# A change to a kernel

A Trainium2 kernel in Tile. Each change is traced through the code before it is run; then its result is given, and at the end why.

## The inputs

From the reference program:

~~~python
D_MODEL = 2048
BATCH = 1
SEQ = 256
DEPTH = 2
N_MIXERS = 2
N_MLSTM = (DEPTH + 1) // 2
N_GDN = DEPTH // 2
CHUNK = 64
EPS = 1e-6
ML_H = 4
ML_DV = D_MODEL // ML_H
ML_DQK = ML_DV // 2
GATE_SOFTCAP = 15.0
GK_H = 16
GV_H = 32
GD_K = 128
GD_V = 128
CONV_K = 4
MEM_LEN = 256
XA_H = 4
XA_DH = 128
D_FF = 4 * D_MODEL
ML_SPLITS = np.cumsum([ML_H * ML_DQK, ML_H * ML_DQK, ML_H * ML_DV, ML_H * ML_DV, ML_H]).tolist()
ML_IN = 2 * ML_H * ML_DQK + 2 * ML_H * ML_DV + 2 * ML_H
GDN_QKV = 2 * GK_H * GD_K + GV_H * GD_V
GDN_SPLITS = np.cumsum([GDN_QKV, GV_H * GD_V, GV_H]).tolist()
GDN_IN = GDN_QKV + GV_H * GD_V + 2 * GV_H
kernel_name = "hybrid_mlstm_gdn_memxattn_sandwich"
_drawn_inputs = setup_inputs
def setup_inputs(seed: int = 0) -> dict:
    key = jax.random.key(seed)
    ks = jax.random.split(key, 24)
    f32 = jnp.float32
    def nrm(k, shape, fan_in):
        return jax.random.normal(k, shape, f32) * (fan_in ** -0.5)
    def gain(k, shape):
        return 1.0 + 0.02 * jax.random.normal(k, shape, f32)
    dt = jnp.exp(jax.random.uniform(ks[20], (N_GDN, GV_H), f32) * (math.log(0.1) - math.log(0.001)) + math.log(0.001))
    return {
        "x": jax.random.normal(ks[0], (BATCH, SEQ, D_MODEL), f32),
        "mem": jax.random.normal(ks[1], (BATCH, MEM_LEN, D_MODEL), f32),
        "norm_g": gain(ks[2], (DEPTH, 6, D_MODEL)),
        "mem_norm_g": gain(ks[3], (D_MODEL,)),
        "w_mem_kv": nrm(ks[4], (D_MODEL, 2 * XA_H * XA_DH), D_MODEL),
        "w_xq": nrm(ks[5], (DEPTH, D_MODEL, XA_H * XA_DH), D_MODEL),
        "w_xo": nrm(ks[6], (DEPTH, XA_H * XA_DH, D_MODEL), XA_H * XA_DH),
        "w_up": nrm(ks[7], (DEPTH, D_MODEL, D_FF), D_MODEL),
        "w_down": nrm(ks[8], (DEPTH, D_FF, D_MODEL), D_FF),
        "mlstm_w_in": nrm(ks[9], (N_MLSTM, D_MODEL, ML_IN), D_MODEL),
        "mlstm_b_gates": jnp.concatenate([0.1 * jax.random.normal(ks[10], (N_MLSTM, ML_H), f32),
                                          3.0 + 3.0 * jax.random.uniform(ks[11], (N_MLSTM, ML_H), f32)], axis=-1),
        "mlstm_head_g": gain(ks[12], (N_MLSTM, ML_H * ML_DV)),
        "mlstm_w_out": nrm(ks[13], (N_MLSTM, ML_H * ML_DV, D_MODEL), ML_H * ML_DV),
        "gdn_w_in": nrm(ks[14], (N_GDN, D_MODEL, GDN_IN), D_MODEL),
        "gdn_conv_w": nrm(ks[15], (N_GDN, CONV_K, GDN_QKV), CONV_K),
        "gdn_a_log": jnp.log(jax.random.uniform(ks[16], (N_GDN, GV_H), f32, 1.0, 16.0)),
        "gdn_dt_bias": dt + jnp.log(-jnp.expm1(-dt)),
        "gdn_norm_g": gain(ks[17], (N_GDN, GD_V)),
        "gdn_w_out": nrm(ks[18], (N_GDN, GV_H * GD_V, D_MODEL), GV_H * GD_V),
    }
def setup_inputs(seed=0):
    import zlib
    import numpy as np
    out = dict(_drawn_inputs(seed))
    spreads = {}
    factors = {}
    for name, (base, spread) in spreads.items():
        noise = np.random.default_rng([zlib.crc32(name.encode()), seed]).standard_normal(out[name].shape)
        drawn = base * np.exp(spread * noise) if base else spread * noise
        out[name] = __import__('jax').numpy.asarray(drawn.astype(out[name].dtype))
    for name, factor in factors.items():
        out[name] = (out[name] * factor).astype(out[name].dtype)
    return out
~~~

## The kernel

This version passes the check below. Parts that the changes do not touch are left out, as marked.

~~~python
from contextlib import ExitStack
import concourse.bass as bass
from concourse import mybir
from concourse.masks import make_identity
from concourse._compat import with_exitstack
F32 = mybir.dt.float32
F32R = mybir.dt.float32r
AF = mybir.ActivationFunctionType
ALU = mybir.AluOpType
AX = mybir.AxisListType
PSUM = bass.MemoryType.PSUM
P = 128
T = 256
D = 2048
KB = D // P
UK = 4
UN = 512
EPS = 1e-6
ML_H, ML_DQK, ML_DV = 4, 256, 512
# ... lines 20 to 31 left out
class Weights:
    def __init__(self, tc, ctx, ahead, bufs):
        self.nc, self.tc = tc.nc, tc
        self.raw = ctx.enter_context(tc.tile_pool(name="wraw", bufs=bufs[0]))
        self.hi = ctx.enter_context(tc.tile_pool(name="whi", bufs=bufs[1]))
        self.lo = ctx.enter_context(tc.tile_pool(name="wlo", bufs=bufs[2]))
        self.plan, self.ready, self.ahead, self.done, self.taken = [], [], ahead, 0, 0
        self.first, self.splits, self.n_pair = 0, None, 0
    def add(self, key, w, k0, kn, n0, nn, tall=False):
        kk, un = (kn, P) if tall else (UK * P, UN)
        for n in range(n0, n0 + nn, un):
            w_n = min(un, n0 + nn - n)
            for k in range(k0, k0 + kn, kk):
                self.plan.append((key, w[k : min(k + kk, k0 + kn), n : n + w_n], None))
    def add_pair(self, key, w, k0, n0, parts, whole):
        src = w[k0 : k0 + 2 * P, n0 : n0 + 2 * UN]
        self.plan += [(key, src, (part, whole)) for part in parts]
# ... lines 49 to 52 left out
    def begin_pair(self, key, src, part, whole):
        nc, i = self.nc, self.done
        nf = 4 if part else 3
        if part == 0:
            self.n_pair += 1
            if whole:
                raw = self.rawp.tile([P, UK, UN], F32, tag=f"xs{self.n_pair % 2}", name=f"rawp{i}")
                rows_ = [raw[:, 0:2, :], raw[:, 2:4, :]]
            else:
                rows_ = [self.raw.tile([P, 2, UN], F32, tag="raw", name=f"raw{i}_{r}") for r in range(2)]
# ... lines 63 to 65 left out
        (rows_, raw), sums = self.rows, self.sums
        hi, lo = [], []
        def split():
            ht = self.hi.tile([P, UK, UN], F32R, tag="hi", name=f"hi{i}")
            lt = self.lo.tile([P, UK, UN], F32R, tag="lo", name=f"lo{i}")
# ... lines 71 to 80 left out
            t = self.tsum.tile([P, UK, UN], F32, tag="tsum", name=f"tsum{i}")
            sums.append(t)
# ... lines 83 to 94 left out
        self.ready.append((key, hi, lo, nf, UN))
        self.done += 1
        return [split]
    def begin(self, place=None):
# ... lines 99 to 101 left out
        key, src, part = self.plan[self.done]
        if part is not None:
            return self.begin_pair(key, src, *part)
        k, n = src.shape
        kb, i = k // P, self.done
        un = UN * UK // kb
        hi, lo, tiles, halves = [], [], [], []
        def take_tiles():
            if place:
                for j in range(kb):
                    for to, t in zip((hi, lo), place(j)):
                        to.append(t)
                return
            tiles.append(self.hi.tile([P, kb, un], F32R, tag="hi", name=f"hi{i}"))
            tiles.append(self.lo.tile([P, kb, un], F32R, tag="lo", name=f"lo{i}"))
# ... lines 117 to 119 left out
        for k0 in range(0, kb, hb):
            raw = self.raw.tile([P, hb, un], F32, tag="raw", name=f"raw{i}_{k0}")
# ... lines 122 to 142 left out
            halves.append(split)
        self.ready.append((key, hi, lo, kb, n))
        self.done += 1
        return halves
    def prefetch(self, n):
        while self.done < min(len(self.plan), self.taken + n):
            for half in self.begin():
                with self.tc.high_priority(offset=self.first):
                    ins = half()
                if self.splits is not None and ins:
                    self.splits.append(ins[1])
    def take(self, key, ahead=None):
        self.prefetch(ahead or self.ahead)
        k, hi, lo, kb, n = self.ready[self.taken]
        assert k == key, (k, key)
# ... lines 158 to 161 left out
def trunk(ctx: ExitStack, tc, x, mem, norm_g, mem_norm_g, w_mem_kv, w_xq, w_xo, w_up, w_down,
# ... lines 163 to 165 left out
    V, S, G, PE = nc.vector, nc.scalar, nc.gpsimd, nc.tensor
    const = ctx.enter_context(tc.tile_pool(name="const", bufs=1))
    ws = Weights(tc, ctx, ahead=3, bufs=(4, 3, 3))
    ws.rawp = const
    acts = ctx.enter_context(tc.tile_pool(name="acts", bufs=1))
    tmp = ctx.enter_context(tc.tile_pool(name="tmp", bufs=2))
    small = ctx.enter_context(tc.tile_pool(name="small", bufs=2))
    ps = ctx.enter_context(tc.tile_pool(name="ps", bufs=1, space=PSUM))
# ... lines 174 to 176 left out
    ws.add("q", w_in, 0, D - UK * P, 0, 512)
    ws.add("gates", w_in, 0, D, 6144, 8, tall=True)
    ws.add("q", w_in, D - UK * P, UK * P, 0, 512)
    v_parts = [(g, j, part) for g in range(2) for j in range(8) for part in range(2)]
    v_after = {}
    for f in range(4, KB):
        ws.add("qk", w_in, 0, D, f * P, P, tall=True)
        v_after[f] = [v_parts.pop(0) for _ in range((3, 3, 2)[(f - 4) % 3])]
# ... lines 185 to 217 left out
    ones = const.tile([P, P], F32, name="ones")
    G.memset(ones, 1.0)
# ... lines 220 to 234 left out
    rows = acts.tile([P, 4, P], F32, tag="h15", name="rows")
# ... lines 236 to 241 left out
    warmed = S.sqrt(warm, ones[:, 0:1])
# ... lines 243 to 246 left out
    def psum(name):
        return ps.tile([P, 512], F32, tag="ps", bufs=3, name=name)
    def acc(name):
        return ps.tile([P, 512], F32, tag="acc", bufs=5, name=name)
    def t256(name, bufs=4):
        return tmp.tile([P, T], F32, tag="t256", bufs=bufs, name=name)
    def feed(tok, c, h, gains, then=None, every=False):
        banks = [psum(f"ltp{kb}") for kb in range(c * 4, c * 4 + 4, 2)]
        for t in range(2):
            for i in range(4):
                PE.transpose(banks[i // 2][:, i % 2 * T + t * P : i % 2 * T + (t + 1) * P],
                             tok[:, t, i * P : (i + 1) * P], ident)
        v, avs = None, []
        for kb, p_ in zip(range(c * 4, c * 4 + 4, 2), banks):
            if then:
                then.pop(0)(v)
            for j in range(2):
                a, v = split_into(h[kb + j], p_[:, j * T : (j + 1) * T], gains(kb + j))
                avs.append((a, v))
        return avs if every else (a, v)
    class Rms:
        def __init__(self, name, n=4):
            self.ss, self.name, self.n = small.tile([P, 2, n], F32, tag=f"ss{n}{name}", name="ss" + name), name, n
        def add(self, src, t, c):
            if self.n == 4:
                junk = tmp.tile([P, 512], F32, tag="pair", bufs=3, name="junk")
            else:
                junk = acts.tile([P, 1024], F32, tag="y0", name="junk")
            return S.activation(junk, src, AF.Square, accum_out=self.ss[:, t, c : c + 1])
        def sums(self):
            r = small.tile([P, 2], F32, tag="s" + self.name, name="s" + self.name)
            V.tensor_reduce(r, self.ss, AX.X, ALU.add)
            return r
        def rstd(self):
            r = self.sums()
            rsqrt(r, r, 1.0 / D, eps_t)
            return r
    def split_into(dst, src, scale=None):
        if scale is None:
            a = S.copy(dst[:, 0:T], src)
            return a, V.tensor_tensor(dst[:, T:], src, dst[:, 0:T], ALU.subtract)
        a = S.activation(dst[:, 0:T], src, AF.Copy, scale=scale)
        return a, V.scalar_tensor_tensor(dst[:, T:], src, scale, dst[:, 0:T], ALU.mult, ALU.subtract)
    def add_square(sums, src, first, eng):
        if first:
            S.activation(sums, src, AF.Square)
        else:
            sq = t256("sq")
            S.activation(sq, src, AF.Square)
            eng.tensor_tensor(sums, sums, sq, ALU.add)
    def token_sums(parts, name):
        p_ = psum(name)
        for i, s_ in enumerate(parts):
            for t in range(2):
                PE.matmul(p_[:, 2 * t : 2 * t + 2], s_[:, t * P : (t + 1) * P], ones[:, 0:2], start=(i == 0 and t == 0),
                          stop=(i == len(parts) - 1), skip_group_check=True)
        return p_[:, 0:4:2]
    def rsqrt(dst, src, scale, bias):
        S.activation(dst, src, AF.Sqrt, bias=bias, scale=scale)
        V.reciprocal(dst, dst)
    def spread(dst, col0, col1):
        for t, c in enumerate((col0, col1)):
            PE.matmul(dst[:, t * P : (t + 1) * P], c.to_broadcast([P, P]), ident, start=True, stop=True)
    class Bank:
        def __init__(self, t, wide):
            self.t, self.wide = t, wide
    def extra_unit(tag, t0):
        def place(j):
            if not isinstance(tag, str):
                return [tag.tile([P, 384], F32R, name=f"xw{i}{j}") for i in range(2)]
            return [acts.tile([P, UN], F32R, tag=f"{tag}{t0 + 4 * i + j}", name=f"xw{tag}{i}{j}") for i in range(2)]
        return ws.begin(place)
    def prod_feat(key, srcs, n_fb, evac, wide=True, before=None, lead=None, apart=None, begun=None):
        nk = len(srcs)
        by_token = lambda ap, t: ap.rearrange("p (h t x) -> p h t x", h=2, t=2)[:, :, t, :]
        for c0 in range(0, n_fb, 4):
            nf = min(4, n_fb - c0)
            accs, k, last_t = None, 0, first_m if begun else None
            if lead and c0 == 0:
                accs = [acc(f"{key}{f}") for f in range(nf)]
                units = [ws.take(key, 1) for _ in range(2)]
                for t in range(2):
                    for i, (hi, lo, kb, n) in enumerate(units):
                        for j in (0, 2, 1, 3):
                            s_ = srcs[i * UK + j]
                            for f in range(nf):
                                PE.matmul(by_token(accs[f], t), hi[j][:, f * P : (f + 1) * P], by_token(s_, t),
                                          start=(t == 0 and i == 0 and j == 0), stop=False, skip_group_check=True)
                        for j in range(UK if t else 0):
                            for f in range(nf):
                                PE.matmul(accs[f][:, T:], lo[j][:, f * P : (f + 1) * P], srcs[i * UK + j][:, 0:T],
                                          start=False, stop=False, skip_group_check=True)
                        lead.between(t * 2 + i)
                k = 2 * UK
            while k < nk:
                if before:
                    before(k // UK)
                hi, lo, kb, n = ws.take(key, 1 if begun and k < 3 * UK else None)
                fw = min(P, n)
# ... lines 346 to 352 stand in the diff
                        for part in range(2):
                            for j in (j0, j0 + 1):
                                for f in range(nf):
                                    m = PE.matmul(accs[f][:, T if part else 0 :], (hi, lo)[part][j][:, f * P : (f + 1) * P],
                                                  srcs[k + j][:, 0 : T if part else 2 * T], start=(k + j + part == 0),
                                                  stop=False, skip_group_check=True)
                                    if last_t:
                                        behind(m, last_t)
                        if j0 == 0:
                            last_t = begun(k // UK, m)
                    order = []
                for f, j in order:
                    a, kk = accs[f], k + j
                    wh, wl = hi[j][:, f * P : f * P + fw], lo[j][:, f * P : f * P + fw]
                    if wide:
                        m = PE.matmul(a[:fw], wh, srcs[kk][:, :], start=(kk == 0), stop=False, skip_group_check=True)
                        if apart:
                            short = PE.matmul(psum("apart")[:, 0:P], ident, ones, start=True, stop=True)
                            behind(short, apart)
                            behind(m, short)
                            apart = None
                        PE.matmul(a[:fw, T:], wl, srcs[kk][:, 0:T], start=False, stop=(kk == nk - 1),
                                  skip_group_check=True)
                    else:
                        PE.matmul(a[:fw, 0:T], wh, srcs[kk][:, 0:T], start=(kk == 0), stop=False)
                        PE.matmul(a[:fw, 0:T], wh, srcs[kk][:, T:], start=False, stop=False)
                        PE.matmul(a[:fw, 0:T], wl, srcs[kk][:, 0:T], start=False, stop=(kk == nk - 1))
                k += kb
            for f in range(nf):
                evac(c0 + f, Bank(accs[f], wide))
    def prod_tall(key, srcs, n_fb, evac, ahead=None, then=None, wide=False):
        for f in range(n_fb):
            hi, lo, nk, n = ws.take(key, ahead)
            a = acc(f"{key}{f}")
            for k in range(nk):
                if wide:
                    PE.matmul(a, hi[k], srcs[k][:, :], start=(k == 0), stop=False, skip_group_check=True)
                    m = PE.matmul(a[:, T:], lo[k], srcs[k][:, 0:T], start=False, stop=(k == nk - 1),
                                  skip_group_check=True)
                    continue
                m = PE.matmul(a[:, 0:T], hi[k], srcs[k][:, 0:T], start=(k == 0), stop=False)
                for o in (then or {}).get(k, ()):
                    behind(m, o)
                PE.matmul(a[:, 0:T], hi[k], srcs[k][:, T:], start=False, stop=False)
                m = PE.matmul(a[:, 0:T], lo[k], srcs[k][:, 0:T], start=False, stop=(k == nk - 1))
            evac(f, Bank(a, wide))
        return m
    def prod_few(key, srcs):
        hi, _, nk, n = ws.take(key)
        a = acc(key)
        for k in range(nk):
            PE.matmul(a[: 2 * n], hi[k][:, : 2 * n], srcs[k][:, :], start=(k == 0), stop=(k == nk - 1))
        d = join(Bank(a, True), key, 2 * n)
        two = small.tile([2 * n, n], F32, tag="two" + key, bufs=1, name="two" + key)
        V.tensor_tensor(two, ident[: 2 * n, 0:n], ident[: 2 * n, n : 2 * n], ALU.add)
        p_ = psum(key + "p")
        for t in range(2):
            PE.matmul(p_[:, t * n : (t + 1) * n], d[: 2 * n, t * P : (t + 1) * P], two, start=True, stop=True)
        return p_[:, 0 : 2 * n].rearrange("p (t n) -> p t n", t=2)
    def prod_tok(key, srcs, n_ch, evac, after=None, post=None, start=None, free=None, split=False):
        nk = len(srcs)
        steps = [(c, k) for c in range(n_ch) for k in range(0, nk, UK)]
        accs, units, end = {}, {}, [None]
        def fetch(i):
            c, k = steps[i]
            if k == 0:
                if start:
                    start(c)
                for t in range(2):
                    accs[c, t] = acc(f"{key}{c}_{t}")
            units[i] = ws.take(key, 2 if i == 0 and nk == UK else None)
        def run(i, t, j0=0, j1=UK):
            c, k = steps[i]
            hi, lo, kb, n = units[i]
            a = accs[c, t]
            for j in range(j0, j1):
# ... lines 429 to 433 left out
        def done(i, t):
            c, k = steps[i]
            if k + UK == nk:
                evac(c, t, accs[c, t])
        pairs, i = [], 0
        while i < len(steps):
            two = i == len(steps) - 2 and (post or split)
            pairs.append((i, i + 1) if two else (i,))
            i += len(pairs[-1])
        for p_ in pairs:
# ... lines 444 to 454 left out
            if post and last:
# ... lines 456 to 458 left out
                if nk > UK:
                    for half in post.units.pop():
                        half()
                    post.units.append(ws.begin())
                post.units.append(ws.begin())
            for t in range(2):
                for i in p_:
                    if t and i == p_[-1] and last and post:
                        run(i, t, 0, UK // 2)
                        post.ahead()
                        run(i, t, UK // 2)
# ... lines 470 to 472 left out
            if after:
                for i in p_:
                    after(steps[i][1] // UK)
# ... lines 476 to 510 left out
    def new_h(n=KB):
        return [acts.tile([P, 2 * T], F32R, tag=f"h{k}", name=f"h{k}") for k in range(n)]
    def new_u(n=KB):
        return [acts.tile([P, 2 * T], F32R, tag=f"u{k}", name=f"u{k}") for k in range(n)]
    def spread_sb(r, name):
        p_ = psum(name)
        spread(p_, r[:, 0:1], r[:, 1:2])
        b = acts.tile([P, T], F32, tag="rb", bufs=2, name="rb")
        S.copy(b, p_[:, 0:T])
        return b
    class Scales:
# ... lines 522 to 524 left out
        def tok(self):
            if "tok" not in self.made:
                self.made["tok"] = self.rstd()
            return self.made["tok"]
        @property
        def row(self):
            if "row" not in self.made:
                self.made["row"] = spread_sb(self.tok, self.name + "_rb")
            return self.made["row"]
    class Post:
        def __init__(self, l, s, nxt, bias=None, warm=False, early=False, y=None):
            self.l, self.s, self.nxt, self.bias, self.g, self.r = l, s, nxt, bias, {}, {}
            self.warm, self.added, self.last_a, self.last_v, self.first = warm, None, None, None, None
            self.y = y or [acts.tile([P, 2, 512], F32, tag=f"y{c}", name=f"y{c}") for c in range(4)]
# ... lines 539 to 542 left out
        def load_gain(self, ch):
            if self.early:
                self.g[ch] = acts.tile([P, 512], F32, tag=f"u{12 + ch}", name=f"g{ch}")
            else:
                self.g[ch] = tmp.tile([P, 512], F32, tag="gain", name=f"g{ch}")
            src = norm_g[self.l : self.l + 1, self.s, ch * 512 : (ch + 1) * 512]
            (nc.gpsimd if self.early else nc.sync).dma_start(self.g[ch], src.to_broadcast([P, 512]))
# ... lines 550 to 552 left out
        def take(self, ch, t, a, plus=False):
# ... lines 554 to 565 left out
            if ch == 3:
                r = self.r[t] = small.tile([P, 1], F32, tag=f"rpost{t}", name="rpost")
                S.activation(r, self.rms.ss[:, t, 3:4], AF.Sqrt, bias=self.pre[t], scale=1.0 / D)
                self.invert = lambda: V.reciprocal(r, r)
# ... lines 570 to 599 left out
        def half(self, ch, t):
            banks = [psum(f"lth{ch}") for _ in range(2)]
            for i in (0, 2, 1, 3):
                PE.transpose(banks[i // 2][:, i % 2 * P : (i % 2 + 1) * P], xk[ch][:, t, i * P : (i + 1) * P], ident)
            for i in (0, 2, 1, 3):
                kb = ch * 4 + i
                if t == 0:
                    self.h[kb] = acts.tile([P, 2 * T], F32R, tag=f"h{kb}", name=f"h{kb}")
# ... lines 608 to 611 left out
        def both(self, ch):
            self.h[ch * 4 : ch * 4 + 4] = [acts.tile([P, 2 * T], F32R, tag=f"h{kb}", name=f"h{kb}")
# ... lines 614 to 671 left out
    mtok = [acts.tile([P, 2, 512], F32, tag=f"y{c}", name=f"mtok{c}") for c in range(4)]
# ... lines 673 to 675 left out
    def squares(rms, tok, c, after):
        for t in range(2):
            behind(rms.add(tok[c][:, t, :], t, c), after)
# ... lines 679 to 689 left out
    small_d(bg, mlstm_b_gates[0:1].to_broadcast([P, 8]))
    def warm_up(n, other=None):
        for _ in range(n):
            m = PE.matmul(idle[:, 0:P], ident, ones, start=True, stop=True)
# ... lines 694 to 698 left out
    cps = psum("cps")
    behind(PE.transpose(cps[:, 0:KB], mrows, ident[:KB, :KB]), warmed)
    V.tensor_copy(cols[:, COL_MEM : COL_MEM + KB], cps[:, 0:KB])
    def columns(i0, i1):
        cps = psum("cps")
# ... lines 704 to 706 left out
    mh, h0 = new_u(), new_h(15)
# ... lines 708 to 717 left out
    def mem_chunk(c, other=None):
        banks = [psum(f"mtp{c}") for _ in range(2)]
# ... lines 720 to 725 left out
        for i in range(4):
            k = c * 4 + i
            chain(*split_into(mh[k], banks[i % 2][:, i // 2 * T : (i // 2 + 1) * T], cols[:, COL_MEM + k : COL_MEM + k + 1]))
            if i % 2:
                chain(*first.pop(0)())
                splits.append(last[1])
# ... lines 732 to 748 left out
    h0 += [acts.tile([P, 2 * T], F32R, tag="h15", name="h15")]
# ... lines 750 to 757 left out
    def h_forms(h):
# ... lines 759 to 763 left out
        s_ = tmp.tile([P, 4, P], F32, tag="gain", name="ssum")
        if j < 4:
            hl = acts.tile([P, 2, 4, P], F32R, tag=f"y{j}", name=f"s{j}")
            h_, l_ = hl[:, 0], hl[:, 1]
        else:
            h_, l_ = (acts.tile([P, 4, P], F32R, tag=f"u{2 * j + i}", name=f"s{j}_{i}") for i in range(2))
# ... lines 770 to 775 left out
        forms.append((h_, l_))
# ... lines 777 to 781 left out
    def ev_vm(c, t, a):
        if t == 0:
            rm.append(mrms.rstd())
# ... lines 785 to 788 left out
    V.tensor_tensor(kmT, kmT, rm_b[:, None, :].to_broadcast([P, XA_H, T]), ALU.mult)
# ... lines 790 to 793 left out
    def x_rest(c):
        if todo:
            k, t = todo.pop(0)
            xrms.add(xk[k][:, t, :], t, k)
    def mlstm(sc, h, rms, before):
        rs = Scales(rms.rstd, "ml")
        qk = [acts.tile([P, 2, T], F32, tag=f"u{f}", name=f"qk{f}") for f in range(8)]
        def ev_qk(f, s_, a):
            d, h_ = qk[f][:, s_, :], t256("h_qk")
            with tc.high_priority(offset=URGENT):
                S.copy(d, a[:, 0:T])
                S.copy(h_, a[:, T:])
            return nc.gpsimd.dma_start(d, h_, accum_op=ALU.add)
        vs = {}
        def keep_v(g, banks, part):
            if part == 0:
                vs.update((2 * g + i, sc.tile([P, 2, 512], F32, tag="v", bufs=4, name="v")) for i in range(2))
                vs["m"] = [tmp.tile([P, 512], F32, tag="pair", bufs=3, name=f"m{i}") for i in (1, 6, 7)]
            (c11, c21), (c12, c22) = ([vs[2 * g + i][:, t, :] for t in range(2)] for i in range(2))
            m1, m6, m7 = vs["m"]
            to = (m1, c11, c12, c22, m6, m7, c21)
            for i in ((0, 1, 2), (3, 4, 5, 6))[part]:
                vs["last"] = S.activation(to[i], banks[i], AF.Copy, scale=-1.0 if i == 6 else 1.0)
            if part:
                for d, a in ((m6, m1), (c11, m1), (m7, m6), (c12, m6), (c12, c22), (c22, m7), (c21, m7)):
                    if g:
                        V.tensor_tensor(d, d, a, ALU.add)
                    else:
                        rest.append((d, a))
        rest = []
        block = lambda k, t: (h[k][:, t * P : (t + 1) * P], h[k][:, T + t * P : T + (t + 1) * P])
        form = lambda i, j: tuple(s_[:, i, :] for s_ in forms[j])
        raw_gates = []
        def first_q(n):
            before(n)
            if n > 1:
                h_forms(h)
            if n == 3:
                raw_gates.append(prod_few("gates", h))
        prod_feat("q", h, 4, lambda f, b: ev_qk(f, 0, b.t), before=first_q)
        gz = small.tile([P, 2, 8], F32, tag="gz", name="gz")
        p_ = raw_gates.pop()
        for t in range(2):
            V.scalar_tensor_tensor(gz[:, t, :], p_[:, t, :], rs.tok[:, t : t + 1], bg, ALU.mult, ALU.add)
        th = small.tile([P, 2, 8], F32, tag="gz2", name="th")
        S.activation(th, gz, AF.Tanh, scale=1.0 / CAP)
        ig, e, u, um, lf = (small.tile([P, 2, 4], F32, tag=f"mg{i}", name=f"mg{i}") for i in range(5))
        V.tensor_scalar(ig, th[:, :, 0:4], CAP, None, ALU.mult)
        S.activation(e, th[:, :, 4:8], AF.Exp, scale=-CAP)
        V.tensor_scalar(u, e, 1.0, None, ALU.add)
        V.tensor_scalar(um, u, -1.0, None, ALU.add)
        V.reciprocal(um, um)
        S.activation(lf, u, AF.Ln)
        V.tensor_tensor(lf, lf, e, ALU.mult)
        V.scalar_tensor_tensor(lf, lf, -1.0, um, ALU.mult, ALU.mult)
        for f in range(4, KB):
            hi, lo, nk, _ = ws.take("qk")
            a = psum("qk")
            for k in range(nk):
                PE.matmul(a, hi[k], h[k][:, :], start=(k == 0), stop=False, skip_group_check=True)
            for k in range(nk):
                PE.matmul(a[:, T:], lo[k], h[k][:, 0:T], start=False, stop=(k == nk - 1), skip_group_check=True)
            joined = ev_qk(f % 8, f // 8, a)
            for _ in range(2 if f == 11 else 1):
                if rest:
                    d, a = rest.pop(0)
                    behind(nc.gpsimd.dma_start(d, a, accum_op=ALU.add), joined)
            for g, j, part in v_after[f]:
                if (j, part) == (0, 0):
                    banks = [acc(f"m{i}") for i in range(5)] + [psum(f"m{i}") for i in range(5, 7)]
                hi, lo, nf, _ = ws.take("v")
                if part == 0:
                    lhs = [block(2 * j, 0), block(2 * j + 1, 0), form(3, j)]
                else:
                    lhs = [form(0, j), form(1, j), form(2, j), block(2 * j + 1, 1)]
                for i in range(nf):
                    (sh, sl), a = lhs[i], banks[3 * part + i]
                    PE.matmul(a, sh, hi[i], start=(j == 0), stop=False)
                    PE.matmul(a, sh, lo[i], start=False, stop=False)
                    PE.matmul(a, sl, hi[i], start=False, stop=(j == 7))
                if j == 7:
# ... lines 875 to 882 stand in the diff
            V.tensor_scalar(l0[:, P:], ones, lf[:, 0, hd : hd + 1], None, ALU.mult)
            V.tensor_scalar(l1, tri_le, lf[:, 1, hd : hd + 1], None, ALU.mult)
            ep = psum("ep")
            PE.matmul(ep[:, 0:P], tri_gt, l0[:, 0:P], start=True, stop=False, skip_group_check=True)
            PE.matmul(ep[:, P : 2 * P], tri_gt, l1, start=False, stop=False, skip_group_check=True)
            PE.matmul(ep[:, 2 * P : 3 * P], tri_gt, l0[:, P:], start=False, stop=False, skip_group_check=True)
            PE.matmul(ep[:, 2 * P : 3 * P], ones, l1, start=False, stop=True, skip_group_check=True)
            dm = sc.tile([P, 3, P], F32, tag="dm", name="dm")
            for blk, st in ((0, 0), (1, 1), (2, 0)):
                S.activation(dm[:, blk, :], ep[:, blk * P : (blk + 1) * P], AF.Exp, bias=ig[:, st, hd : hd + 1])
            for blk in range(2):
                V.tensor_tensor(dm[:, blk, :], dm[:, blk, :], tri_le, ALU.mult)
            sp = psum("sp")
            for blk, st, tt in ((0, 0, 0), (1, 1, 1), (2, 0, 1)):
                for f in range(2):
                    PE.matmul(sp[:, blk * P : (blk + 1) * P], qk[hd * 2 + f][:, 1, st * P : (st + 1) * P],
                              qk[hd * 2 + f][:, 0, tt * P : (tt + 1) * P], start=(blk == 0 and f == 0),
                              stop=(f == 1), skip_group_check=True)
            pm_ = sc.tile([P, 3, P], F32, tag="pm", bufs=4, name="pm")
# ... lines 902 to 926 stand in the diff
            v = vs[hd]
            for t in range(2):
                behind(S.activation(v[:, t, :], v[:, t, :], AF.Copy, scale=rs.tok[:, t : t + 1]), vs["last"])
            for f in range(4):
                c = f * P
                np_ = psum("np")
                PE.matmul(np_[:, 0:T], v[:, 0, c : c + P], pm[hd][:, 0:3:2, :], start=True, stop=False,
                          skip_group_check=True)
                PE.matmul(np_[:, P:T], v[:, 1, c : c + P], pm[hd][:, 1, :], start=False, stop=True,
                          skip_group_check=True)
# ... lines 937 to 943 stand in the diff
            V.tensor_tensor(cb, cb, rd_, ALU.mult)
            cp = psum("cp")
            spread(cp, cb[:, 0:1], cb[:, 1:2])
            for f in range(4):
# ... lines 948 to 955 stand in the diff
            V.tensor_tensor(d, d, num[f // 4][:, f % 4, :], ALU.mult)
            split_into(y[f], d)
# ... lines 958 to 964 stand in the diff
        return y, Post(0, 1, (0, 2))
    def out_proj(key, y, post, free, plus=False, more=None):
        post.more = more
        prod_tok(key, y, 4, lambda ch, t, a: post.take(ch, t, a, plus), post=post, free=free)
        return post.advance()
    def cross(sc, l, lead):
        h, rms = lead.h, lead.x_rms
        rs = small.tile([P, 2], F32, tag="rs", name="rs")
        kmT = sc.tile([P, XA_H, T], F32, bufs=1, name="kmT")
        nc.gpsimd.dma_start(kmT.rearrange("p h m -> p (h m)"), km_d)
        vm = sc.tile([P, 2, 512], F32, bufs=1, name="vm")
        nc.gpsimd.dma_start(vm.rearrange("p m d -> p (m d)"), vm_d)
        prs, sums, soft, then = [], [], [], {}
        def scales(c):
            if c == 3:
                rt = rms.rstd()
                V.tensor_scalar(rs, rt, XA_DH ** -0.5, None, ALU.mult)
                S.activation(warm, rt[:, 0:1], AF.Exp)
        def ev_q(f, b):
            qT = sc.tile([P, T], F32, tag="xq", name="xq")
            join(b, "xq", dst=qT)
            sp = psum("xs")
            for t in range(2):
                m = PE.matmul(sp[:, t * T : (t + 1) * T], qT[:, t * P : (t + 1) * P], kmT[:, f, :], start=True, stop=True)
            then[4 * f + 2] = [m]
            mx = small.tile([P, 2], F32, tag="mx", name="mx")
            V.tensor_reduce(mx, sp.rearrange("p (t m) -> p t m", t=2), AX.X, ALU.max)
            V.scalar_tensor_tensor(mx, mx, -1.0, rs, ALU.mult, ALU.mult)
            pr = sc.tile([P, 2, T], F32, tag="pr", bufs=4, name="pr")
            sm = small.tile([P, 2], F32, tag="sm", name="sm")
            for t in range(2):
                a = S.activation(pr[:, t, :], sp[:, t * T : (t + 1) * T], AF.Exp, bias=mx[:, t : t + 1],
                                 scale=rs[:, t : t + 1], accum_out=sm[:, t : t + 1])
            sums.append(sm)
            V.reciprocal(sm, sm)
            for t in range(2):
                v = V.tensor_scalar(pr[:, t, :], pr[:, t, :], sm[:, t : t + 1], None, ALU.mult)
            prs.append(pr)
            soft.append((a, v))
        prod_feat("xq", h, XA_H - 1, ev_q, before=scales, lead=lead)
        o = new_u(XA_H)
        def attend(f):
            tp = psum("xt")
            for m in range(2):
                for t in range(2):
                    PE.transpose(tp[:, m * T + t * P : m * T + (t + 1) * P], prs[f][:, t, m * P : (m + 1) * P], ident)
            prT = sc.tile([P, 2, T], F32, tag="prT", name="prT")
            S.copy(prT, tp.rearrange("p (m t) -> p m t", m=2))
            op = psum("xop")
            for m in range(2):
                PE.matmul(op[:, 0:T], vm[:, m, f * P : (f + 1) * P], prT[:, m, :], start=(m == 0), stop=(m == 1))
            return split_into(o[f], op[:, 0:T])
        done = [attend(f) for f in range(XA_H - 1)]
        prod_tall("xq", h, 1, lambda f, a: ev_q(XA_H - 1, a), ahead=1, then=then)
        for halves, others in ((lead.units[1][1:], soft[0]), (ws.begin(), done[1])):
            for half in halves:
                for ins, other in zip(half(), others):
                    behind(ins, other)
        attend(XA_H - 1)
        S.sqrt(warm, sums[-1][:, 0:1])
        return out_proj("xo", o, Post(l, 3, (l, 4), warm=True, early=True), (("h", 8), ("u", 4)))
    def mlp_bias(rms):
        s2 = small.tile([P, 2], F32, tag="s2", name="s2")
        V.tensor_scalar(s2, rms.sums(), 1.0 / D, EPS, ALU.mult, ALU.add)
        V.scalar_tensor_tensor(s2, s2, EPS, s2, ALU.mult, ALU.mult)
        return s2
    class Half:
        made, late = 0, []
        def __init__(self, mp, par, combine, by_dma=True):
            self.mp, self.combine, self.by_dma, self.forms = mp, combine, by_dma, []
            self.u = [acts.tile([P, 2 * T], F32R, tag=f"u{par * FK + k}", name=f"u{par * FK + k}") for k in range(FK)]
        def evac(self, f, b):
            if f % 4 == 0:
                self.full = self.mp.tile([P, 4, T], F32, tag="u32", bufs=2, name="u32")
            full, h_ = self.full[:, f % 4, :], t256("h_up")
            with tc.high_priority(offset=URGENT):
# ... lines 1041 to 1047 left out
            Half.late.append((self, f, self.full))
# ... lines 1049 to 1062 left out
        def combos(self, half, all_):
# ... lines 1064 to 1067 left out
            h_, l_ = (acts.tile([P, 4, 2, P], F32R, tag=f"y{2 + n}", name=f"s{n}") if i == 2 else
# ... lines 1069 to 1076 left out
            self.forms.append((h_, l_))
# ... lines 1078 to 1083 left out
    def mlp(l, lead):
        mp_stack = ExitStack()
        mp = ws.tsum = mp_stack.enter_context(tc.tile_pool(name="mp", bufs=1))
        h = lead.h
        Half.made = 0
        cur = Half(mp, 0, True, False)
        prod_feat("up", h, FK, cur.evac, lead=lead)
# ... lines 1091 to 1093 left out
        def store(i, n, st):
            pending.append((i, n, st))
        def send(count, after=None, copied=None):
# ... lines 1097 to 1107 left out
        def keep(i, tiles, tag=None):
            n = len(tiles)
            if tag:
                st = acts.tile([P, 2, 512], F32, tag=tag, name="kept")
# ... lines 1112 to 1127 left out
        def keep_plain(ch, t, a):
            st = tmp.tile([P, 1, 512], F32, tag="pair", bufs=3, name="kept")
            if (ch, t) == (0, 1):
                S.activation(st[:, 0, :], a, AF.Copy, scale=-1.0)
                minus.append(st)
# ... lines 1133 to 1135 left out
            if t and ch:
                V.tensor_tensor(minus[0], minus[0], st, ALU.add)
                store(13, 1, minus.pop())
# ... lines 1139 to 1156 left out
            one, two = (tmp.tile([P, 512], F32, tag="gain", name=f"m{i}") for i in (1, 6))
# ... lines 1158 to 1169 left out
            m7 = tmp.tile([P, 512], F32, tag="gain", name="m7")
# ... lines 1171 to 1175 left out
        def new_y(g):
            return [acts.tile([P, 2, 512], F32, tag=f"y{2 * g + ch}", name=f"y{2 * g + ch}") for ch in range(2)]
        y = {}
        for c in range(NQ - 1):
            full, half, end = c in FULL, c == FULL[-1] + 1, c == NQ - 2
            nxt = Half(mp, (c + 1) % 2, not end, not end)
            for f in range(FK):
                hi, lo, nk, _ = ws.take("up")
                a = psum("up")
# ... lines 1185 to 1207 left out
                if j == 0 and parts[0] == 0:
                    banks = [acc(f"m{i}") for i in range(5)] + [psum(f"m{i}") for i in range(5, 7)]
# ... lines 1210 to 1237 left out
        post.bias = mlp_bias(lead.x_rms)
# ... lines 1239 to 1248 left out
    def softplus(z, n):
        a, e, u, m, r = (acts.tile([P, 2, n], F32, tag=f"u{8 + i}", name="sp_" + nm) for i, nm in enumerate("aeumr"))
# ... lines 1251 to 1257 left out
        V.reciprocal(r, r)
# ... lines 1259 to 1263 left out
    def gdn(g0, lead):
        h, rms = lead.h, lead.x_rms
# ... lines 1266 to 1273 left out
        rs = Scales(rms.rstd, "gd")
        nrk = g0.tile([P, 2, GK_H], F32, name="nrk")
        bq = g0.tile([P, 2, GK_H], F32, name="bq")
        def conv(ch, a, dst):
# ... lines 1278 to 1280 left out
            padded.append(V.tensor_tensor(pad[:, 3:], d, rs.row, ALU.mult))
# ... lines 1282 to 1288 left out
        def prod_v(c):
            vts[c] = [acts.tile([P, 2, T], F32, tag=f"u{c % 2 * 2 + i}", name=f"vT{c}_{i}") for i in range(2)]
            return prod_tall("gv", h, 4, lambda f, a: conv(32 + c * 4 + f, a, vts[c][f // 2][:, f % 2, :]),
                             wide=c not in steps)
        def store_v(c):
            for t in range(2):
                vp = psum("vp")
                for f in range(4):
                    PE.transpose(vp[:, f * P : (f + 1) * P], vts[c][f // 2][:, f % 2, t * P : (t + 1) * P], ident)
                o_ = acts.tile([P, 512], F32, tag=f"u{14 + t}", name=f"v4_{c}_{t}")
# ... lines 1299 to 1302 left out
        with tc.tile_pool(name="gd1", bufs=1) as sc:
            dtb = sc.tile([P, 32], F32, name="dtb")
            nc.scalar.dma_start(dtb, gdn_dt_bias[0:1].to_broadcast([P, 32]))
            na = sc.tile([P, 32], F32, name="na")
            nc.scalar.dma_start(na, gdn_a_log[0:1].to_broadcast([P, 32]))
            z = sc.tile([P, 2, 64], F32, name="ab_z")
            def gates():
                p_ = prod_few("ab", h)
                for t in range(2):
                    V.tensor_scalar(z[:, t, 0:32], p_[:, t, 0:32], rs.tok[:, t : t + 1], -1.0, ALU.mult, ALU.mult)
                    V.scalar_tensor_tensor(z[:, t, 32:64], p_[:, t, 32:64], rs.tok[:, t : t + 1], dtb, ALU.mult, ALU.add)
# ... lines 1314 to 1319 left out
                p_ = psum("suf")
# ... lines 1321 to 1324 left out
                cumr = acts.tile([32, 2 * P], F32, tag="u13", name="cumr")
# ... lines 1326 to 1335 left out
            def load_rows(grp):
                rows_of[grp] = []
                for tt in range(2):
                    r_ = acts.tile([P, 4, P], F32, tag=f"u{8 + grp % 2 * 2 + tt}", name="grow")
                    src = g_d[grp * 4 : grp * 4 + 4, tt * P : (tt + 1) * P]
                    nc.gpsimd.dma_start(r_, src.unsqueeze(0).to_broadcast([P, 4, P]))
                    rows_of[grp].append(r_)
            def decays(grp):
                dm = [acts.tile([P, 2, 3, P], F32, tag=f"y{grp % 2 * 2 + i}", name="gdm") for i in range(2)]
                gr = rows_of.pop(grp)
# ... lines 1346 to 1358 left out
            def prod_q(c):
                def ev(f, a):
                    if f == 0:
                        qks[c] = [acts.tile([P, 2, T], F32, tag=f"u{(c % 2) * 4 + i}", name=f"gqk{c * 4 + i}")
# ... lines 1363 to 1366 left out
                else:
                    prod_feat("gq", h, 4, ev, lead=lead)
                    behind(S.activation(na, na, AF.Exp), lead.last_a)
            def prod_k(c):
                prod_tall("gk", h, 4, lambda f, a: conv(16 + c * 4 + f, a, qks[c][f][:, 0, :]), wide=True)
            def norms(c):
                sp = psum("l2")
                for i in range(4):
                    sq = acts.tile([P, 2, T], F32, tag=f"u{12 + i % 2}", name="l2sq")
                    S.activation(sq, qks[c][i], AF.Square)
                    for a_ in range(2):
                        for t in range(2):
                            o_ = (((a_ * 2 + t) * 4) + i) * 2
                            PE.matmul(sp[:, o_ : o_ + 2], sq[:, a_, t * P : (t + 1) * P], ones[:, 0:2], start=True, stop=True)
# ... lines 1381 to 1386 left out
            def pairs(grp):
                dm = decays(grp)
                at = g0.tile([P, 6, 4, P], F32, tag="at", name="at")
                for kh in range(2):
# ... lines 1391 to 1393 left out
                    p0, p1 = psum("g0"), psum("g1")
# ... lines 1395 to 1402 left out
                    for v2 in range(2):
                        hh = kh * 2 + v2
                        V.tensor_tensor(at[:, :, hh, :].rearrange("p (a b) i -> p a b i", a=2), gm,
                                        dm[kh][:, v2, :, :][:, None, :, :].to_broadcast([P, 2, 3, P]), ALU.mult)
# ... lines 1407 to 1413 left out
            def early_z(c):
                def ev(ch, t, a):
                    o_ = acts.tile([P, 512], F32, tag=f"u{14 + t}", name="zst")
                    S.activation(o_, a, AF.Silu, scale=rs.tok[:, t : t + 1])
# ... lines 1418 to 1433 left out
            p_ = psum("rkT")
# ... lines 1435 to 1439 left out
        with tc.tile_pool(name="gd2", bufs=1) as sc:
            def solve():
# ... lines 1442 to 1444 left out
                tn = [acts.tile([P, 32, 32], F32, tag=f"y{2 + i}", name="tnt") for i in range(2)]
                clear = G.memset(tm, 0.0)
                G.memset(tm.rearrange("p s c i -> p s (c i)")[:, :, 0:1024:33], 1.0)
                work = g0.tile([P, 2560], F32, tag="at", name="solve_w")
# ... lines 1449 to 1453 left out
                behind(V.tensor_tensor(am, am, rki.to_broadcast([P, 2, 32, 32]), ALU.mult), after)
                for s in range(31):
                    n, w = 31 - s, s + 1
                    p_ = pv[:, :, 0 : w * n].rearrange("p s (c i) -> p s c i", i=n)
                    m = V.tensor_tensor(p_, tm[:, :, 0:w, s : s + 1].to_broadcast([P, 2, w, n]),
                                        am[:, :, s : s + 1, s + 1 :].to_broadcast([P, 2, w, n]), ALU.mult)
# ... lines 1460 to 1468 left out
            for c in range(2, 8):
                prod_v(c)
                n = steps.get(c, 0)
# ... lines 1472 to 1478 left out
        with tc.tile_pool(name="gd3", bufs=1) as sc:
# ... lines 1480 to 1484 left out
            ab = g0.tile([P, 6, 4, P], F32, tag="at", name="ab")
# ... lines 1486 to 1511 left out
            def core(grp, zs, ys):
                if grp + 1 < GV_H // 4:
                    load(grp + 1)
                vt, tf, tn = vs.pop(grp), tfs[grp % 2], tns[grp % 2]
# ... lines 1516 to 1519 left out
                np_ = psum("np")
# ... lines 1521 to 1527 left out
                for c2 in range(2):
                    V.tensor_tensor(na_[q2[c2]].rearrange("p (t k i) -> p t k i", t=2, k=2),
                                    np_[q2[c2], 0:T].rearrange("p (t k i) -> p t k i", t=2, k=2),
                                    nrk[q2[c2], :, grp * 2 : grp * 2 + 2].unsqueeze(3).to_broadcast([32, 2, 2, 64]),
                                    ALU.mult)
                xp, lead_ = psum("xp"), None
# ... lines 1534 to 1546 left out
                np_ = psum("np")
                xp = psum("xp")
# ... lines 1549 to 1554 left out
                V.tensor_tensor(na_[half[1]].rearrange("p (t k i) -> p t k i", t=2, k=2),
                                np_[half[1]].rearrange("p (t k i) -> p t k i", t=2, k=2),
                                nrk[half[1], :, grp * 2 : grp * 2 + 2].unsqueeze(3).to_broadcast([64, 2, 2, P]), ALU.mult)
# ... lines 1558 to 1563 left out
                for tt in range(2):
                    if tt == 1:
                        cp = psum("cp")
# ... lines 1567 to 1575 left out
                    wp = psum("wp")
# ... lines 1577 to 1582 left out
                for tt in range(2):
                    op = psum("op")
# ... lines 1585 to 1592 left out
                    ops.append(op)
                load_ab(grp + 1, 1)
                for tt in range(2):
                    sv = ss[:, tt, :].rearrange("p (k v) -> p k v", k=2)
                    V.scalar_tensor_tensor(sv, sv, 1.0 / 128, bq[:, tt, grp * 2 : grp * 2 + 2].unsqueeze(2).to_broadcast(
                        [P, 2, 2]), ALU.mult, ALU.add)
                S.sqrt(ss, ss)
                V.reciprocal(ss, ss)
# ... lines 1601 to 1605 left out
                tps, lead_ = [psum("otp") for _ in range(2)], None
# ... lines 1607 to 1613 left out
            def gate(g4):
                zs = acts.tile([P, 2, 512], F32, tag=f"y{g4 % 2}", name="zs")
                prod_tok("gz", h, 1, lambda ch, t, a: S.activation(zs[:, t, :], a, AF.Silu, scale=rs.tok[:, t : t + 1]))
                return zs
            y = new_u()
# ... lines 1619 to 1627 left out
            def later(ch):
                core(4 + ch, zss.pop(4 + ch), y2[ch * 4 : ch * 4 + 4])
# ... lines 1630 to 1632 left out
    for l in range(2):
        if l == 0:
            with tc.tile_pool(name="ml", bufs=2) as sc:
                y, post = mlstm(sc, h0, xrms, x_rest)
            ts_stack.close()
        else:
            ws.first = 400
            with tc.tile_pool(name="g0", bufs=1) as g0:
                y, post = gdn(g0, lead)
            ws.first = 0
        with tc.tile_pool(name="wx", bufs=1) as wx:
            key, free = (("g_out", (("u", 8), ("u", 0))), ("m_out", (("h", 8), ("u", 0))))[l == 0]
            lead = out_proj(key, y, post, free, l == 1, wx)
            with tc.tile_pool(name="xa", bufs=2) as sc:
                lead = cross(sc, l, lead)
        lead = mlp(l, lead)
# ... lines 1649 to 1651 left out
def kernel(**inputs):
# ... lines 1653 to 1658 left out
    for name in _INS:
        a = np.ascontiguousarray(inputs[name])
        arrays[f"in_{name}"] = a
        args.append(nc.dram_tensor(f"in_{name}", a.shape, mybir.dt.from_np(a.dtype), kind="ExternalInput").ap())
    args.append(nc.dram_tensor("out_x", inputs["x"].shape, F32, kind="ExternalOutput").ap())
# ... lines 1664 to 1667 left out
~~~

## The check

Each version is built for the chip and then run in the instruction-level simulator with its race detector on. The run must end, and the outputs must be finite and agree with the reference within bounds. A version can fail by a data race, a semaphore race, a deadlock, NaN or inf, wrong values, a read of memory that it has not written, or a refusal by the build. The simulator fills memory that was never written with NaN and refuses most reads of bytes that still belong to an earlier tile. Tile gives a tile its slot at its first write; tiles of one tag take their slots in the order in which the code first writes them, while other ready work may be reordered; a deadlock over slots is found when the kernel is built.

## Change 1, to the kernel above

~~~diff
--- before.py
+++ after.py
@@ -346,7 +346,7 @@
                 if accs is None:
                     accs = [acc(f"{key}{c0 + f}") for f in range(nf)]
                 order = [(f, j) for f in range(nf) for j in range(kb)]
-                if c0 == 0 and k == (2 * UK if lead else 0):
+                if c0 == 0 and k == (2 * UK if lead else 0) and key != "o":
                     order = [(f, j) for j in range(kb) for f in range(nf)]
                 if begun:
                     for j0 in (0, 2):
@@ -875,8 +875,9 @@
                     keep_v(g, banks, part)
             if len(forms) < 8:
                 h_forms(h)
-        pm = []
-        for hd in range(ML_H):
+        pm, rds = {}, {}
+        rq = sc.tile([P, 2], F32, tag="rq", bufs=1, name="rq")
+        def head_in(hd):
             l0 = t256("l0")
             l1 = sc.tile([P, P], F32, tag="l1", name="l1")
             V.tensor_scalar(l0[:, 0:P], tri_le, lf[:, 0, hd : hd + 1], None, ALU.mult)
@@ -902,25 +903,21 @@
             for blk, st in ((0, 0), (1, 1), (2, 0)):
                 V.scalar_tensor_tensor(pm_[:, blk, :], sp[:, blk * P : (blk + 1) * P], rs.tok[:, st : st + 1],
                                        dm[:, blk, :], ALU.mult, ALU.mult)
-            pm.append(pm_)
-        dp = psum("dp")
-        for hd in range(ML_H):
+            pm[hd] = pm_
+            dp = psum("dp")
             for t, blks in ((0, (0,)), (1, (2, 1))):
                 for i, b in enumerate(blks):
-                    c = (hd * 2 + t) * 2
-                    PE.matmul(dp[:, c : c + 2], pm[hd][:, b, :], ones[:, 0:2], start=(i == 0), stop=(i == len(blks) - 1))
-        rd = sc.tile([P, 8], F32, tag="rd", bufs=1, name="rd")
-        nd = sc.tile([P, 8], F32, tag="nd", bufs=1, name="nd")
-        rq = sc.tile([P, 2], F32, tag="rq", bufs=1, name="rq")
-        V.tensor_scalar(rq, rs.tok, ML_DQK ** -0.5, None, ALU.mult)
-        to_q = rq[:, None, :].to_broadcast([P, ML_H, 2])
-        by_head = lambda a: a.rearrange("p (h t) -> p h t", t=2)
-        V.tensor_tensor(by_head(nd), by_head(dp[:, 0:16:2]), to_q, ALU.mult)
-        V.tensor_scalar(rd, nd, -1.0, None, ALU.mult)
-        V.tensor_tensor(rd, rd, nd, ALU.max)
-        V.tensor_scalar(rd, rd, 1.0, None, ALU.max)
-        V.reciprocal(rd, rd)
-        V.tensor_tensor(by_head(rd), by_head(rd), to_q, ALU.mult)
+                    PE.matmul(dp[:, 2 * t : 2 * t + 2], pm_[:, b, :], ones[:, 0:2], start=(i == 0), stop=(i == len(blks) - 1))
+            if hd == 0:
+                V.tensor_scalar(rq, rs.tok, ML_DQK ** -0.5, None, ALU.mult)
+            rd = rds[hd] = sc.tile([P, 2], F32, tag="rd", name="rd")
+            nd = sc.tile([P, 2], F32, tag="nd", name="nd")
+            V.tensor_tensor(nd, dp[:, 0:4:2], rq, ALU.mult)
+            V.tensor_scalar(rd, nd, -1.0, None, ALU.mult)
+            V.tensor_tensor(rd, rd, nd, ALU.max)
+            V.tensor_scalar(rd, rd, 1.0, None, ALU.max)
+            V.reciprocal(rd, rd)
+            V.tensor_tensor(rd, rd, rq, ALU.mult)
         num = [acts.tile([P, 4, T], F32, tag=f"y{k}", name=f"num{k}") for k in range(4)]
         def head_out(hd):
             hs = sc.tile([P, T], F32, tag="hs", name="hs")
@@ -937,7 +934,7 @@
                 S.copy(num[hd][:, f, :], np_[:, 0:T])
                 add_square(hs, num[hd][:, f, :], f == 0, V)
             cb = sc.tile([P, 2], F32, tag="cb", name="cb")
-            rd_ = rd[:, hd * 2 : hd * 2 + 2]
+            rd_ = rds.pop(hd)
             V.tensor_tensor(cb, token_sums([hs], "hs"), rd_, ALU.mult)
             V.tensor_tensor(cb, cb, rd_, ALU.mult)
             rsqrt(cb, cb, 1.0 / ML_DV, eps_t)
@@ -948,8 +945,9 @@
                 c = COL_HEAD + hd * 4 + f
                 V.scalar_tensor_tensor(num[hd][:, f, :], num[hd][:, f, :], cols[:, c : c + 1], cp[:, 0:T],
                                        ALU.mult, ALU.mult)
-        y = new_u()
+        y = []
         def ev_o(f, a):
+            y.append(acts.tile([P, 2 * T], F32R, tag=f"u{f}", name=f"u{f}"))
             d = join(a, "o")
             V.tensor_tensor(d, d, rs.row, ALU.mult)
             S.activation(d, d, AF.Sigmoid)
@@ -958,7 +956,9 @@
         def heads(_):
             n = len(turns)
             turns.append(n)
-            if n % 4 == 0:
+            for hd in {1: (0,), 2: (1,), 3: (2, 3)}.get(n, ()):
+                head_in(hd)
+            if n in (2, 5, 9, 13):
                 head_out(n // 4)
         turns = []
         prod_feat("o", h, KB, ev_o, before=heads)
~~~

### Trace

1. The diff, hunk by hunk.
   - `prod_feat`: for `key == "o"` the first unit uses f-major order. It touches the four `acc` banks.
   - The `pm` list and the `for hd` loop become dicts `pm`, `rds` and a function `head_in(hd)`. `rq` is now declared ahead of it, with `bufs=1`.
   - The shared `dp` becomes one `psum("dp")` per head. `rd` and `nd` go from [P, 8], `bufs=1`, to [P, 2] under tags "rd" and "nd" of pool "ml", whose default is `bufs=2`.
   - `head_out` takes `rds.pop(hd)`.
   - `y = new_u()` becomes an append in `ev_o`, with tag `u{f}`.
   - `heads` calls `head_in` at n = 1, 2, 3 and `head_out` at n = 2, 5, 9, 13.

2. Order of matmuls. For c0 = 0, k = 0 the order was (f0,j0), (f1,j0)...; it is now (f0,j0), (f0,j1)... Each f has its own bank, and `start=(kk == 0)` falls on j = 0, which is still first in each bank. The following `a[:fw, T:]` matmul has start False and adds on columns T: that the wide matmul has just written. The Trainium skill's PSUM page states that the first matmul of a group clears the bank's bits and later ones add where the bit is set. Each bank holds only its own group, so the sums are the same up to rounding.

3. Call schedule. `prod_feat("o", h, KB, ...)` has c0 = 0, 4, 8, 12 and four k units each, so `heads` runs 16 times, n = 0..15.
   - n=0: nothing.
   - n=1: head_in(0).
   - n=2: head_in(1), head_out(2 // 4 = 0).
   - n=3: head_in(2), head_in(3).
   - n=5: head_out(1).
   - n=9: head_out(2).
   - n=13: head_out(3).

   `ev_o` for f = 0..3 follows n=3 and reads `num[0]`, made at n=2. f = 4..7 follows n=7 and reads `num[1]`, made at n=5. f = 8..11 follows n=11 and f = 12..15 follows n=15. Every `num` is written before its reader, and `pm[hd]` precedes its `head_out` each time.

4. Do the y tiles overwrite qk? `qk[f]` lives in u0..u7, and `head_in(3)` reads qk[6] and qk[7]. It is traced at n=3, before the first `ev_o` writes u0. The first write of y0 waits for qk[0]'s readers, which are already traced and do not depend on y. u8..u15 held the forms for j = 4..7, last read in the "v" units before this product. `y.append` runs with f = 0..15 in order, so `y[f]` exists for `split_into(y[f], d)` and the returned list has 16 entries. No overlap.

5. `dp` per head. For t=0, one matmul goes to columns 0:2 with start and stop. For t=1, block 2 with start goes to columns 2:4, then block 1 adds. The second start clears bits, not data, so columns 0:2 keep their completed sum. `dp[:, 0:4:2]` reads columns 0 and 2, both written; the shape [P, 2] matches `nd` and `rq`. The vector instruction has one PSUM input, `dp`, while `rq` is in SBUF, which is legal. In the old layout column 2*(hd*2+t) carried the same value. `rq` is written at hd = 0 before the first `nd`, and its one slot lives through hd = 3.

6. Arithmetic per head: nd = dp*rq; rd = max(-nd, nd, 1), inverted, times rq. The old code did the same on [P, 4, 2]. `rd_` enters three products into `cb`, and `rds.pop(hd)` is called once with the handle kept. Values agree.

7. PSUM slots. Tag "ps" has 3 banks. `head_in` uses ep, sp and dp. Their readers are the Exp activations, the `pm_` products and the `nd` product. None needs a later ps tile. `head_out` uses np, hs and cp in turn, each evacuated by ScalarE or VectorE. Tag "acc" has 5 banks; the product holds 4 and releases them through `ev_o`. Could `ev_o` for c0 = 0 need something after c0 = 4's banks? It needs `num[0]` and `rs.row`, both obtainable already. No cycle here. Tile orders accesses to the banks.

8. Slots of "rd": two slots, four heads. rd0 is written at n=1 and rd1 at n=2. head_out(0) at n=2 reads rd0 and frees it, so rd2 at n=3 gets that slot. rd3 is first written in head_in(3), also at n=3, while rd1's last read is in head_out(1) at n=5. Is that a cycle? rd3's `V.tensor_scalar(rd, nd, -1.0, ...)` must wait for head_out(1)'s three `cb` products. The question is whether those depend on rd3.
   - head_out(1) reads vs[1], pm[1], rs.tok and rd1, all made without rd3.
   - Its ps tiles follow dp3. dp3's only reader is the `nd` product. That writes nd3, whose slot is nd1's, free once rd1's max is done. So dp3 is released without rd3.
   - nd3 stays held until rd3 is written, but no fifth nd tile exists.
   - hs and cb have two slots each. head_out(1) takes their second tiles.
   - t256 tiles for `l0`, `sq` and the joins of f = 0..3 are freed by work that does not touch rd3.
   - The accs of c0 = 4 at n=4 need `ev_o` f = 0..3, which needs `num[0]`, `rs.row` and the slots of `qk[0]` to `qk[3]`, none of them made from rd3.

   So only rd3's own chain stalls, and its sole consumer is head_out(3). Slots are assigned at first write and other ready work may be reordered past a blocked write, so head_out(1) can be placed first. rd3 then takes rd1's slot. The dependency graph is acyclic.

9. Does a VectorE queue in program order undo step 8? The queue order is the scheduler's output, and the blocked write is emitted only after its slot is free. rd2, read at n=9, keeps rd0's former slot, and nobody else claims it.

10. Other sc tags. pm has `bufs=4`, so all four heads stay live: pm3 comes at n=3 while pm1..pm3 are unread, which fits. l1 and dm are consumed within `head_in`. v has `bufs=4`. ig and lf sit in `small` under mg tags, and no later tile in the printed product reuses those tags. rs.tok persists as before. The lines that define `join` are left out; its later call form is unchanged.

11. Space. rd and nd hold two 8-byte tiles each instead of one of 32 bytes. Growth is negligible even with padding.

12. Weighing. Reordering the heads into the product leaves values, bank groups and u-tag lifetimes intact. The riskiest access is rd3's first write with two "rd" slots while rd1 is unread. It is closed by `rd_ = rds.pop(hd)` in head_out(1), whose inputs never pass through rd3, so the scheduler can run it first. The remaining risk is a build deadlock if that reordering is not found. The forecast is a pass.

Verdict before the run: it passes the check (chance of passing: 70 in 100).

### Result

The version passed the check.

## Why change 1 passed

A near version deadlocked:

~~~text
DeadlockException: Deadlock detected!
Tile g2_3730 (needed by I-3731, InstDMACopy from kernel.py::549) is waiting for a slot of tag 'gain' of pool 'tmp' (bufs=2); all of that tag's slots are held by g0_3576, g1_3578.
Tile u4_2385 (needed by I-2958, InstTensorCopy from kernel.py::286) is waiting for a slot of tag 'u4' (without tag= or offset=, a tile's tag is its name) of pool 'acts' (bufs=1); all of that tag's slots are held by qk4_771.
Tile u5_2386 (needed by I-2967, InstTensorCopy from kernel.py::286) is waiting for a slot of tag 'u5' (without tag= or offset=, a tile's tag is its name) of pool 'acts' (bufs=1); all of that tag's slots are held by qk5_772.
[cut]
~~~

From that version to this one:

~~~diff
--- before.py
+++ after.py
@@ -946,6 +946,7 @@
                 V.scalar_tensor_tensor(num[hd][:, f, :], num[hd][:, f, :], cols[:, c : c + 1], cp[:, 0:T],
                                        ALU.mult, ALU.mult)
-        y = new_u()
+        y = []
         def ev_o(f, a):
+            y.append(acts.tile([P, 2 * T], F32R, tag=f"u{f}", name=f"u{f}"))
             d = join(a, "o")
             V.tensor_tensor(d, d, rs.row, ALU.mult)
@@ -956,7 +957,7 @@
             n = len(turns)
             turns.append(n)
-            if n == 1 or n in (4, 8, 12):
-                head_in(n // 4)
-            if n == 2 or n in (5, 9, 13):
+            for hd in {1: (0,), 2: (1,), 3: (2, 3)}.get(n, ()):
+                head_in(hd)
+            if n in (2, 5, 9, 13):
                 head_out(n // 4)
         turns = []
~~~

The weak place is tags u0 to u7 of `acts` (`bufs=1`). They hold `qk`, and `ev_o` reuses them for `y`. `y[f]` gets its slot only after the last reader of `qk[f]`, the `sp` matmuls in `head_in(f // 2)`.

The line `{1: (0,), 2: (1,), 3: (2, 3)}.get(n, ())` puts all four `head_in` calls at n = 1 to 3. The first `ev_o` follows n = 3, so every `qk` reader precedes every `y` write.

The near version called `head_in(n // 4)` at n = 1, 4, 8, 12. `ev_o` for f = 4 to 7 follows n = 7, but `qk4` and `qk5` are read by `head_in(2)` at n = 8. The message names this: u4 and u5 wait, held by `qk4_771` and `qk5_772`.

The loop likely closes through `t256` (`bufs=4`). If `join` takes its tile there (its body is not printed), f = 4 to 7 hold all four slots until their `split_into`, so `l0` of `head_in(2)` gets none. For f = 2 and 3 only two would be held, so `head_in(1)` could run. The `gain` wait is likely downstream.

The rule comes from the stated slot behaviour and the message: a slot is given at first write, and tiles of one tag are first written in code order. Moving the `tile()` call into `ev_o` is therefore likely inert; no run isolates it.

The trace in hindsight. The forecast was right. Step 4, with the call schedule of step 3, decided it: `head_in(3)` is traced at n = 3, before the first `ev_o` writes u0. The trace did not count the `t256` slots that likely make a later `head_in` fatal.

Steps 7 and 8 rest partly on `join`, whose body is left out. Steps 8 and 9 rest on the scheduler placing `head_out(1)` before the blocked write of `rd3`. The result settles that doubt for the build: two "rd" slots for four heads found an order, with `rd1` freed at n = 5. It says nothing about the chip.

To carry over. When work is interleaved into a product whose evacuation reuses `bufs=1` tags, list for each output the trip that first writes it and the trip that traces the old tile's last reader. Where the reader comes later, count the temporaries that the blocked outputs hold.
